# A change to a kernel

A Trainium2 kernel in raw Bass. Each change is traced through the code before it is run; then its result is given, and at the end why.

## The inputs

From the reference program:

~~~python
D_MODEL = 1024
BATCH = 1
SEQ = 256
DEPTH = 4
CHUNK = 64
N_MIXERS = 3
HEAD_DIM = 64
N_HEADS = D_MODEL // HEAD_DIM
FOX_BLOCK = 128
B_LEFT_CHUNKS = 8
REL_CLIP = 128
C_KV_HEADS = N_HEADS // 8
C_GROUP = N_HEADS // C_KV_HEADS
C_WINDOW = 128
C_LEFT_CHUNKS = C_WINDOW // CHUNK - 1
ROPE_THETA = 10000.0
D_FF = 2816
CONV_WIDTH = 3
PLE_DIM = 256
EPS = 1e-6
FORGET_BIAS = 4.0
N_A = (DEPTH + 2) // 3
N_B = (DEPTH + 1) // 3
N_C = DEPTH // 3
kernel_name = "hybrid_streaming_fox_relpos_swa_convffn"
_drawn_inputs = setup_inputs
def setup_inputs(seed: int = 0) -> dict:
    key = jax.random.key(seed)
    ks = jax.random.split(key, 24)
    f32 = jnp.float32
    D = D_MODEL
    nrm = lambda k, shape, s: jax.random.normal(k, shape, f32) * s
    gain = lambda k, shape: 1.0 + 0.05 * jax.random.normal(k, shape, f32)
    c_cols = D + 2 * C_KV_HEADS * HEAD_DIM
    return {
        "x": nrm(ks[0], (BATCH, SEQ, D), 1.0),
        "p": nrm(ks[1], (DEPTH, BATCH, SEQ, PLE_DIM), 1.0),
        "attn_norm": gain(ks[2], (DEPTH, D)),
        "w_in_a": nrm(ks[3], (N_A, D, 3 * D + N_HEADS), D ** -0.5),
        "b_f": FORGET_BIAS + 0.5 * jax.random.normal(ks[4], (N_A, N_HEADS), f32),
        "qn_a": gain(ks[5], (N_A, HEAD_DIM)),
        "kn_a": gain(ks[6], (N_A, HEAD_DIM)),
        "w_in_b": nrm(ks[7], (N_B, D, 3 * D), D ** -0.5),
        "rel_bias": nrm(ks[8], (N_B, 2 * REL_CLIP + 1, N_HEADS), 0.5),
        "qn_b": gain(ks[9], (N_B, HEAD_DIM)),
        "kn_b": gain(ks[10], (N_B, HEAD_DIM)),
        "w_in_c": nrm(ks[11], (N_C, D, c_cols), D ** -0.5),
        "sinks": nrm(ks[12], (N_C, N_HEADS), 0.5),
        "qn_c": gain(ks[13], (N_C, HEAD_DIM)),
        "kn_c": gain(ks[14], (N_C, HEAD_DIM)),
        "w_o": nrm(ks[15], (DEPTH, D, D), D ** -0.5),
        "ffn_norm": gain(ks[16], (DEPTH, D)),
        "w_up": nrm(ks[17], (DEPTH, D, 2 * D_FF), D ** -0.5),
        "conv_w": nrm(ks[18], (DEPTH, CONV_WIDTH, 2 * D_FF), CONV_WIDTH ** -0.5),
        "conv_b": nrm(ks[19], (DEPTH, 2 * D_FF), 0.01),
        "w_down": nrm(ks[20], (DEPTH, D_FF, D), D_FF ** -0.5),
        "ple_norm": gain(ks[21], (DEPTH, D)),
        "w_ple_gate": nrm(ks[22], (DEPTH, D, D), D ** -0.5),
        "w_ple_proj": nrm(ks[23], (DEPTH, PLE_DIM, D), PLE_DIM ** -0.5),
    }
def setup_inputs(seed=0):
    import zlib
    import numpy as np
    out = dict(_drawn_inputs(seed))
    spreads = {}
    factors = {'qn_a': 3.612,
     'kn_a': 4.14,
     'qn_b': 8.0,
     'kn_b': 8.0,
     'sinks': 8.0,
     'qn_c': 8.0,
     'kn_c': 8.0,
     'conv_b': 4.768,
     'ple_norm': 3.917}
    for name, (base, spread) in spreads.items():
        noise = np.random.default_rng([zlib.crc32(name.encode()), seed]).standard_normal(out[name].shape)
        drawn = base * np.exp(spread * noise) if base else spread * noise
        out[name] = __import__('jax').numpy.asarray(drawn.astype(out[name].dtype))
    for name, factor in factors.items():
        out[name] = (out[name] * factor).astype(out[name].dtype)
    return out
~~~

## The kernel

This version passes the check below. Parts that the changes do not touch are left out, as marked.

~~~python
from contextlib import ExitStack
import concourse.bass as bass
from concourse import mybir
import numpy as np
F32 = mybir.dt.float32
F32R = mybir.dt.float32r
ALU = mybir.AluOpType
ACT = mybir.ActivationFunctionType
AX = mybir.AxisListType
P = 128
D = 1024
SEQ = 256
DEPTH = 4
TT = SEQ // P
KC = D // P
HEADS = 16
HD = 64
D_FF = 2816
FC = D_FF // P
PLE = 256
EPS = 1e-6
CHUNK = 64
BIG = 1.0e30
FOX, REL, SWA = 0, 1, 2
MIXER = [i % 3 for i in range(DEPTH)]
UNIT = 2048
HALF = UNIT // 2
RING = 4
RAW = 4
IN_UNITS = {FOX: 12, REL: 12, SWA: 5}
ROW_UNITS = 4
DOWN_UNITS = FC // 2
DOWN_TAIL = 3
FIRST_IN, FIRST_O, FIRST_PLE, FIRST_UP, FIRST_DOWN, FIRST_GATE = [], [], [], [], [], []
_u = 0
for _m in MIXER:
    FIRST_IN.append(_u)
    FIRST_O.append(_u + IN_UNITS[_m])
    FIRST_PLE.append(FIRST_O[-1] + ROW_UNITS)
    FIRST_UP.append(FIRST_PLE[-1] + 1)
    FIRST_DOWN.append(FIRST_UP[-1] + FC)
    FIRST_GATE.append(FIRST_DOWN[-1] + DOWN_UNITS)
    _u = FIRST_GATE[-1] + ROW_UNITS
UNITS = _u
BLOCKS = {
    FOX: [("q", 0, 2), ("k", 0, 2), ("q", 1, 2), ("k", 1, 2), ("v", 0, 2), ("v", 1, 2)],
    REL: [("q", 0, 2), ("k", 0, 2), ("q", 1, 2), ("k", 1, 2), ("v", 0, 2), ("v", 1, 2)],
    SWA: [("kv", 0, 1), ("q", 0, 2), ("q", 1, 2)],
}
SEQUENCE = {m: [(0, 0), (1, 0), (0, 1), (1, 1)] + [(i, t) for i in range(2, len(b)) for t in range(TT)]
            for m, b in BLOCKS.items()}
FIRST_BLOCK = [sum(len(BLOCKS[m]) for m in MIXER[:i]) for i in range(DEPTH)]
ITEMS = {m: [s for s in SEQUENCE[m] if b[s[0]][0] != "v"] for m, b in BLOCKS.items()}
VS = {m: [s for s in SEQUENCE[m] if "v" in b[s[0]][0]] for m, b in BLOCKS.items()}
FIRST_ITEM = [sum(len(ITEMS[m]) for m in MIXER[:i]) for i in range(DEPTH)]
FIRST_V = [sum(len(VS[m]) for m in MIXER[:i]) for i in range(DEPTH)]
C_MASKF, C_MASKW, C_MASKB, C_SEL, C_COS, C_SIN, C_END = np.cumsum([0, SEQ, SEQ, 64, HEADS, 64, 128]).tolist()
S_GAIN, S_SINK, S_END = np.cumsum([0, DEPTH * 2 * HD, HEADS]).tolist()
CUM_LO = 32
PAIRS = HEADS // 2
LAG = {FOX: 1, REL: 1, SWA: 2}
EARLY_PIECES = {FOX: 8, REL: 8, SWA: 3}
STEP_PIECES = {FOX: {0: (8, 9), 1: (10, 11), 2: (12,), 3: (13,), 4: (14,), 5: (15,)}, SWA: {0: (3,)}}
STEP_PIECES[REL] = STEP_PIECES[FOX]
ITEMS_AFTER_PIECE = {FOX: {1: (2,), 3: (3,), 6: (4,), 7: (5,)}, SWA: {0: (2,), 1: (3,)}}
ITEMS_AFTER_PIECE[REL] = ITEMS_AFTER_PIECE[FOX]
STEP_ITEMS = {FOX: {1: (6, 7)}, REL: {1: (6, 7)}, SWA: {2: (4,), 3: (5,)}}
RSTD_ORDER = {FOX: range(8), REL: range(8), SWA: (0, 2, 1, 3, 4, 5)}
STEP_O = {FOX: {6: ((0, 0),), 7: ((1, 0),), 8: ((0, 1), (1, 1))},
          SWA: {6: ((0, 0),), 8: ((1, 0), (0, 1)), 9: ((1, 1),), 10: ((2, 0),)}}
STEP_O[REL] = STEP_O[FOX]
O_TAIL = {FOX: ((2, 0), (2, 1), (3, 0), (3, 1)), SWA: ((2, 1), (3, 0), (3, 1))}
O_TAIL[REL] = O_TAIL[FOX]
BEFORE_STEP_V = {FOX: {2: (1,)}, REL: {2: (1,)}, SWA: {}}
STEP_V = {FOX: {1: (0,), 4: (2,), 5: (3,)}, SWA: {}}
STEP_V[REL] = STEP_V[FOX]
STEP_SPLITS = {FOX: {1: (16,), 2: (17, 18), 3: (19,), 4: (20,), 5: (21,), 6: (22,), 7: (23,)},
               SWA: {3: (4,), 4: (5,), 5: (6,), 6: (7,), 7: (8,), 8: (9,)}}
STEP_SPLITS[REL] = STEP_SPLITS[FOX]
LAST_UNIT = [u for L in range(DEPTH) for u in (FIRST_PLE[L] - 1, FIRST_GATE[L] - 1, FIRST_GATE[L] + ROW_UNITS - 1)]
def last_block(m):
    return len(BLOCKS[m]) - 1
def item_heads(m, block):
    return 2 if BLOCKS[m][block][0] == "kv" else 8
def pieces(m):
    return [(i, g, t) for i in range(2, len(BLOCKS[m])) for g in range(BLOCKS[m][i][2]) for t in range(TT)]
class Chain:
    def __init__(self, engine, sem):
        self.engine, self.sem, self.n = engine, sem, 0
    def inc(self, ins):
        ins.then_inc(self.sem, 1)
        self.n += 1
    def wait(self):
        self.engine.wait_ge(self.sem, self.n)
def over_units(engine, first, count, body, peel=False):
    turns = count // RING
    def call(j, i):
        u = first + j
        half = lambda q: ((2 * u + q) % RAW, (2 * u + q) // RAW + 1 + (0 if i is None else i * (2 * RING // RAW)))
        body(u if i is None else i * RING + u, u % RING, half, j if i is None else i * RING + j)
    for j in range(RING if peel else 0):
        call(j, None)
    with engine.Fori(int(peel), turns) as i:
        for j in range(RING):
            call(j, i)
    for j in range(turns * RING, count):
        call(j, None)
def half_of(u):
    return lambda q: ((2 * u + q) % RAW, (2 * u + q) // RAW + 1)
def trunk(nc, weights, x_in, p_in, gains, gain0_in, smalls, gainT_in, bf_in, conv, wf_in, rel_in, ident_in, consts_in, out):
    with ExitStack() as ctx:
        sb = lambda name, shape, dt=F32, c=ctx: c.enter_context(nc.sbuf_tensor(name, shape, dt))
        sem = lambda name: ctx.enter_context(nc.semaphore(name))
        w_raw = sb("w_raw", [P, RAW, HALF])
        w_hi = sb("w_hi", [P, RING, UNIT], F32R)
        w_lo = sb("w_lo", [P, RING, UNIT], F32R)
        x = sb("x", [P, TT, D])
        tok = sb("tok", [P, TT, D])
        hT = sb("hT", [P, KC, 2, SEQ], F32R)
        hT_hi, hT_lo = hT[:, :, 0, :], hT[:, :, 1, :]
        gain = sb("gain", [P, D])
        ident = sb("ident", [P, P])
        consts = sb("consts", [P, C_END])
        small = sb("small", [P, S_END])
        nsink = sb("nsink", [P, HEADS])
        gainT = sb("gainT", [P, DEPTH, 2])
        gain0 = sb("gain0", [P, KC])
        conv_sb = sb("conv_sb", [P, DEPTH, FC, 8])
        wf_raw = sb("wf_raw", [P, 2, KC, HEADS])
        wf_hi = sb("wf_hi", [P, 2, KC, HEADS], F32R)
        wf_lo = sb("wf_lo", [P, 2, KC, HEADS], F32R)
        p_hi = sb("p_hi", [P, 2, SEQ], F32R)
        p_lo = sb("p_lo", [P, 2, SEQ], F32R)
        ssq = sb("ssq", [P, TT, 2])
        rstd = sb("rstd", [P, TT])
        hsum = sb("hsum", [P, 4, 8])
        hrstd = sb("hrstd", [P, 2, 8])
        neghalf = sb("neghalf", [P, 8])
        nmax = sb("nmax", [P, 2, HEADS])
        den = sb("den", [P, 2, HEADS])
        esink = sb("esink", [P, 2, HEADS])
        bf = sb("bf", [HEADS, 2])
        sel = sb("sel", [P, HEADS], F32R)
        cum = sb("cum", [P, SEQ], F32R)
        with ExitStack() as ffn:
            gT_hi = sb("gT_hi", [P, FC, SEQ], F32R, ffn)
            gT_lo = sb("gT_lo", [P, FC, SEQ], F32R, ffn)
            gate_c = sb("gate_c", [P, 2, SEQ], F32, ffn)
            up_c = sb("up_c", [P, 2, SEQ], F32, ffn)
            cross_c = sb("cross_c", [P, 2, SEQ], F32, ffn)
            both_c = sb("both_c", [P, 2, SEQ], F32, ffn)
            pp = sb("pp", [P, TT, D], F32, ffn)
        with ExitStack() as early:
            sb("unused", [P, 20 * SEQ], F32, early)
            p_late = sb("p_late", [P, 2, SEQ], F32, early)
        qT_hi = sb("qT_hi", [P, HEADS // 2, SEQ], F32R)
        qT_lo = sb("qT_lo", [P, HEADS // 2, SEQ], F32R)
        kT_hi = sb("kT_hi", [P, HEADS // 2, SEQ], F32R)
        kT_lo = sb("kT_lo", [P, HEADS // 2, SEQ], F32R)
        v_hi = sb("v_hi", [P, TT, D], F32R)
        v_lo = sb("v_lo", [P, TT, D], F32R)
        pT_hi = sb("pT_hi", [P, 2, 2, 3 * P], F32R)
        pT_lo = sb("pT_lo", [P, 2, 2, 3 * P], F32R)
        qn = sb("qn", [P, 3, 512])
        with ExitStack() as only_fox:
            fz = sb("fz", [HEADS, SEQ], F32, only_fox)
            fe = sb("fe", [HEADS, SEQ], F32, only_fox)
            fmin = sb("fmin", [HEADS, SEQ], F32, only_fox)
        with ExitStack() as only_swa:
            rope_c = sb("rope_c", [P, 512], F32, only_swa)
            rope_s = sb("rope_s", [P, 2, 512], F32, only_swa)
            qr = sb("qr", [P, TT, HEADS], F32, only_swa)
            rtab = sb("rtab", [P, 2, 2, TT, HD], F32, only_swa)
        with ExitStack() as only_rel:
            rel = sb("rel", [P, 2, 2, SEQ], F32, only_rel)
            p_end = sb("p_end", [P, 2, SEQ], F32, only_rel)
        def p_raw(L):
            return p_late[:] if MIXER[L] == SWA else p_end[:]
        tok_row = tok[:].rearrange("p t d -> p (t d)")
        SC = {FOX: 4, REL: 4, SWA: 6}
# ... lines 181 to 183 left out
        def sc(m, h):
            slot = h % SC[m]
            return sc_tok[:, slot, :] if slot < 4 else sc_gain[:, slot - 4, :]
        psum = ctx.enter_context(nc.psum_tensor("bank", [P, 8, 512], F32))
# ... lines 188 to 197 left out
        def in_bank(i, t):
            return acc[2 * t + i] if i < 2 else acc[2 + t] if i == 3 else acc[t]
        def item_bank(m, i):
            if m == SWA and i >= 4:
                return acc[i - 4]
            return aux[i - 2] if 2 <= i < 4 else aux[2 + i % 2]
        def rstd_count(L, i):
            return FIRST_ITEM[L] + RSTD_ORDER[MIXER[L]].index(i) + 1
        def value_bank(pair):
            return aux[2 + pair % 2]
        def pt_bank(h):
            return acc[2 + h % 2]
        def up_banks(L, slot):
            b = 4 + 2 * ((slot - FIRST_UP[L]) % 2)
            return psum[:, b:b + 2, :]
        o_banks = [acc[0], acc[1], aux[0], aux[1]]
        ple_banks = [aux[2], aux[3], acc[2], acc[3]]
        def row_bank(n, t, b):
            return (o_banks if n % 3 == 1 else acc)[2 * t + b]
# ... lines 217 to 236 left out
        ssq_ready = sem("ssq_ready")
        rstd_ready = sem("rstd_ready")
        tok_ready = sem("tok_ready")
        tr_done = sem("tr_done")
# ... lines 241 to 299 left out
        def wait_tile(engine, update, t, b):
            if b == 0:
                engine.wait_ge(half_done, 2 * update + t + 1)
            elif t == 0:
                engine.wait_ge(tile_done, update + 1)
            else:
                engine.wait_ge(unit_used, LAST_UNIT[update] + 1)
        def wait_block(engine, L, i, t):
            if t == 0:
                engine.wait_ge(in_done, FIRST_BLOCK[L] + i + 1)
            else:
                engine.wait_ge(unit_used, FIRST_IN[L] + sum(b[2] for b in BLOCKS[MIXER[L]][:i + 1]))
        def group(L, name):
            return {"o": range(FIRST_O[L], FIRST_O[L] + ROW_UNITS),
                    "down": range(FIRST_GATE[L] - DOWN_TAIL, FIRST_GATE[L]),
                    "gate": range(FIRST_GATE[L], FIRST_GATE[L] + ROW_UNITS)}[name]
        def item_cols(m, n):
            return item_heads(m, ITEMS[m][n][0]) * HD
        def item_place(m, n):
            kind, c, _ = BLOCKS[m][ITEMS[m][n][0]]
            return ((qT_hi, qT_lo) if kind == "q" else (kT_hi, kT_lo)) + (4 * c, 2 if kind == "kv" else 4)
        def item_gain(L, i):
            which = 0 if BLOCKS[MIXER[L]][ITEMS[MIXER[L]][i][0]][0] == "q" else 1
            return gainT[:, L, which:which + 1]
# ... lines 324 to 349 left out
        def _(act):
            own = Chain(act, act_own)
            def split_hi(u, slot, half, first=False, halves=(0, 1)):
                for q in halves:
                    raw, loads = half(q)
                    act.wait_ge(raw_landed[raw], loads * 16)
                    if not first and q == halves[0]:
                        act.wait_ge(unit_used, u - (RING - 1))
                    nc.scalar.activation(w_hi[:, slot, q * HALF:(q + 1) * HALF], w_raw[:, raw, :], ACT.Copy).then_inc(hi_ready, 1)
            def split_next(u):
                if u + RING < UNITS:
                    split_hi(u + RING, u % RING, half_of(u + RING))
            def split_half(first, j):
                u = first + j // 2 + RING
                split_hi(u, u % RING, half_of(u), halves=(j % 2,))
            def later(half):
                return lambda q: (half(q)[0], half(q)[1] + 2 * RING // RAW)
            def split_looped(u, slot, half, k):
                split_hi(u + RING, slot, later(half))
            def square(n, t):
                for b in range(2):
                    c = slice(b * 512, (b + 1) * 512)
                    if n:
                        act.wait_ge(x_ready, 4 * (n - 1) + 2 * t + b + 1)
                    elif b == 0:
                        act.wait_ge(x_landed[t], 16)
                    ins = nc.scalar.activation(tok[:, t, c], x[:, t, c], ACT.Square, scale=D ** -0.5,
                                               accum_out=ssq[:, t, b:b + 1])
                ins.then_inc(ssq_ready, 1)
            def round_hT(n, t):
# ... lines 380 to 392 left out
            def sigmoids(L, t):
                for b in range(2):
                    wait_tile(act, 3 * L + 2, t, b)
                    nc.scalar.activation(tok[:, t, b * 512:(b + 1) * 512], acc[2 * t + b][:, :],
                                         ACT.Sigmoid).then_inc(sg_ready, 1)
# ... lines 398 to 432 left out
            for L in range(DEPTH):
                m = MIXER[L]
                item0, v0 = FIRST_ITEM[L], FIRST_V[L]
                def copy_items(*items):
                    for i in items:
                        n = item0 + i
                        act.wait_ge(qk_tr, n + 1)
                        hi, _, c, k = item_place(m, i)
                        t = ITEMS[m][i][1]
                        nc.scalar.activation(hi[:, c:c + k, t * P:(t + 1) * P],
                                             item_bank(m, i)[:, 0:k * P].rearrange("p (c s) -> p c s", c=k),
                                             ACT.Copy, scale=1.0 if m == SWA else item_gain(L, i)).then_inc(qkT_hi_ready, 1)
# ... lines 445 to 461 left out
                def evacuate_v(j):
                    blk, t = VS[m][j]
                    c = BLOCKS[m][blk][1]
                    wait_block(act, L, blk, t)
                    nc.scalar.activation(v_hi[:, t, c * 512:(c + 1) * 512], in_bank(blk, t)[:, :], ACT.Copy).then_inc(v_hi_ready, 1)
                def gate_logs():
                    act.wait_ge(f_z, L // 3 + 1)
                    own.inc(nc.scalar.activation(fe[:], fz[:], ACT.Abs))
                    own.wait()
                    own.inc(nc.scalar.activation(fe[:], fe[:], ACT.Exp, scale=-1.0))
                    own.wait()
                    nc.scalar.activation(fe[:], fe[:], ACT.Ln, bias=1.0).then_inc(f_ln, 1)
                def round_cum():
                    act.wait_ge(cum_sum, L // 3 + 1)
                    act.wait_ge(cum_zero, 1)
                    nc.scalar.activation(cum[HD:HD + HEADS, :], fz[:], ACT.Copy)
                    nc.scalar.activation(cum[0:HEADS, :], fz[:], ACT.Copy).then_inc(cum_hi_ready, 1)
# ... lines 479 to 537 left out
                def sink_exps(pair):
                    act.wait_ge(esum_ready, pair + 1)
                    hs = slice(2 * pair, 2 * pair + 2)
                    nc.scalar.activation(esink[:, :, hs], esink[:, :, hs], ACT.Exp).then_inc(esink_ready, 1)
                def round_pT(h):
                    g = HEADS * L + h
                    pair = h // 2
                    act.wait_ge(pt_done, g + 1)
                    if PAIRS * L + pair >= 2:
                        act.wait_ge(pv_done, PAIRS * L + pair - 1)
                    nc.scalar.activation(pT_hi[:, pair % 2, h % 2, :], pt_bank(h)[:, 0:3 * P], ACT.Copy).then_inc(pt_hi_ready, 1)
                def round_o(pair):
                    act.wait_ge(pv_done, PAIRS * L + pair + 1)
                    if m != SWA:
                        act.wait_ge(unit_used, FIRST_IN[L] + (11 if pair < 4 else 12))
                    else:
                        act.wait_ge(unit_used, FIRST_IN[L] + 5)
                    for e in range(2):
                        r = slice(e * HD, (e + 1) * HD)
                        ins = nc.scalar.activation(hT_hi[r, pair, :], value_bank(pair)[r, e * SEQ:(e + 1) * SEQ], ACT.Copy)
                    ins.then_inc(o_hi_ready, 1)
                for s in range(PAIRS + LAG[m] + 2):
# ... lines 560 to 589 left out
                    if s == PAIRS + 1:
                        split_next(FIRST_O[L])
                n1 = 3 * L + 1
                split_next(FIRST_O[L] + 1)
                split_next(FIRST_O[L] + 2)
                square(n1, 0)
                square(n1, 1)
                act.wait_ge(ple_first, L + 1)
                for b in range(2):
                    nc.scalar.activation(pp[:, 0, b * 512:(b + 1) * 512], ple_banks[b][:, :], ACT.Copy).then_inc(pp_first, 1)
                round_hT(n1, 0)
                split_half(FIRST_O[L] + 3, 0)
                round_hT(n1, 1)
                split_half(FIRST_O[L] + 3, 1)
                split_next(FIRST_PLE[L])
                def silu(b, count):
                    act.wait_ge(conv_done, count)
                    nc.scalar.activation(gate_c[:, b, :], gate_c[:, b, :], ACT.Silu).then_inc(silu_done, 1)
                def round_g(b, count, k):
                    act.wait_ge(prod_done, count)
                    nc.scalar.activation(gT_hi[:, k, :], gate_c[:, b, :], ACT.Copy).then_inc(gT_hi_ready, 1)
# ... lines 611 to 645 left out
        def _(dve):
            own = Chain(dve, dve_own)
            def split_lo(u, slot, half, halves=(0, 1)):
                for q in halves:
                    dve.wait_ge(hi_ready, u * 2 + (q + 1))
                    cols = slice(q * HALF, (q + 1) * HALF)
                    nc.vector.tensor_tensor(w_lo[:, slot, cols], w_raw[:, half(q)[0], :], w_hi[:, slot, cols].bitcast(F32),
                                            ALU.subtract).then_inc(lo_ready, 1)
            def split_next(u):
                if u + RING < UNITS:
                    split_lo(u + RING, u % RING, half_of(u + RING))
            def split_half(first, j):
                u = first + j // 2 + RING
                split_lo(u, u % RING, half_of(u), halves=(j % 2,))
            def split_looped(u, slot, half, k):
                split_lo(u + RING, slot, half)
            def add_tile(n, t):
                for b in range(2):
                    c = slice(b * 512, (b + 1) * 512)
                    wait_tile(dve, n - 1, t, b)
                    nc.vector.tensor_tensor(x[:, t, c], x[:, t, c], row_bank(n, t, b)[:, :], ALU.add).then_inc(x_ready, 1)
            def add_gated(L, t):
                for b in range(2):
                    c = slice(b * 512, (b + 1) * 512)
                    dve.wait_ge(sg_ready, 4 * L + 2 * t + b + 1)
                    if t == 0 and b == 0:
                        dve.wait_ge(pp_first, 2 * (L + 1))
                        dve.wait_ge(pp_second, 2 * (L + 1))
                    own.inc(nc.vector.tensor_tensor(tok[:, t, c], tok[:, t, c], pp[:, t, c], ALU.mult))
                    own.wait()
                    nc.vector.tensor_tensor(x[:, t, c], x[:, t, c], tok[:, t, c], ALU.add).then_inc(x_ready, 1)
            def normalise(n, t):
                dve.wait_ge(rstd_ready, 2 * n + t + 1)
                if n:
                    dve.wait_ge(gain_landed, 16 * n)
                for b in range(2):
                    c = slice(b * 512, (b + 1) * 512)
                    if n == 0:
                        nc.vector.tensor_scalar(tok[:, t, c], x[:, t, c], rstd[:, t:t + 1], None, ALU.mult).then_inc(tok_ready, 1)
                        continue
                    nc.vector.scalar_tensor_tensor(tok[:, t, c], x[:, t, c], rstd[:, t:t + 1], gain[:, c],
                                                   ALU.mult, ALU.mult).then_inc(tok_ready, 1)
            def rest_hT(n, t, parts=(0, 1)):
                for b in parts:
                    dve.wait_ge(hT_hi_ready, 4 * n + 2 * t + b + 1)
                    if n == 0:
                        for k in range(4 * b, 4 * b + 4):
                            part = (slice(None), k, slice(t * P, (t + 1) * P))
                            ins = nc.vector.scalar_tensor_tensor(hT_lo[part], row_bank(0, t, b)[:, (k - 4 * b) * P:(k - 4 * b + 1) * P],
                                                                 gain0[:, k:k + 1], hT_hi[part].bitcast(F32), ALU.mult, ALU.subtract)
                        ins.then_inc(hT_ready, 1)
                        continue
                    part = (slice(None), slice(4 * b, 4 * b + 4), slice(t * P, (t + 1) * P))
                    nc.vector.tensor_tensor(hT_lo[part], row_bank(n, t, b)[:, :].rearrange("p (c s) -> p c s", c=4),
                                            hT_hi[part].bitcast(F32), ALU.subtract).then_inc(hT_ready, 1)
            def norm(n, units, add, between=None):
                units = list(units)
                add(0)
                if n % 3 == 0:
                    split_half(units[0], 0)
                    normalise(n, 0)
                    split_half(units[0], 1)
                    split_half(units[1], 0)
                    rest_hT(n, 0)
                    split_half(units[1], 1)
                    add(1)
                    split_next(units[-2])
                else:
                    normalise(n, 0)
                    for u in units[:-2]:
                        split_next(u)
                    rest_hT(n, 0)
                    split_next(units[-2])
                    add(1)
                if between:
                    split_next(units[-1])
                    normalise(n, 1)
                    between()
                    rest_hT(n, 1)
                else:
                    normalise(n, 1)
                    split_next(units[-1])
                    rest_hT(n, 1)
            dve.wait_ge(x_landed[0], 16)
            normalise(0, 0)
            dve.wait_ge(gain0_landed, 16)
            for b in range(2):
                split_lo(0, 0, half_of(0), halves=(b,))
                rest_hT(0, 0, parts=(b,))
            split_lo(1, 1, half_of(1))
            dve.wait_ge(x_landed[1], 16)
            normalise(0, 1)
            split_lo(2, 2, half_of(2))
            rest_hT(0, 1)
            split_lo(3, 3, half_of(3))
            dve.wait_ge(wf_hi_ready, 1)
            nc.vector.tensor_tensor(wf_lo[:], wf_raw[:], wf_hi[:].bitcast(F32), ALU.subtract).then_inc(wf_ready, 1)
            for L in range(DEPTH):
                m = MIXER[L]
                item0, v0 = FIRST_ITEM[L], FIRST_V[L]
                def sum_item(i):
                    n, cols = item0 + i, item_cols(m, i)
                    dve.wait_ge(sq_ready, n + 1)
                    if i >= 4:
                        dve.wait_ge(hrstd_ready, rstd_count(L, i - 4))
                    elif item0:
                        dve.wait_ge(hrstd_ready, item0)
                    nc.vector.reduce_sum(hsum[:, n % 4, 0:cols // HD],
                                         sq[:, 0:cols].rearrange("p (h d) -> p h d", d=HD),
                                         axis=AX.X).then_inc(hsum_ready, 1)
                def turn_item(i):
# ... lines 757 to 768 left out
                        dve.wait_ge(qn_ready, n - 1)
                    halves = lambda a: a.rearrange("p (h a d) -> p h a d", a=2, d=HD // 2)
                    src, dst, table = halves(qn[:, n % 3, 0:cols]), halves(rope_s[:, i % 2, 0:cols]), rtab[:, which, 1, t, :]
                    for a in range(2):
                        ins = nc.vector.tensor_tensor(dst[:, :, a, :], src[:, :, 1 - a, :],
                                                      table[:, (1 - a) * HD // 2:(2 - a) * HD // 2].unsqueeze(1)
                                                      .to_broadcast([P, heads, HD // 2]), ALU.mult)
                    ins.then_inc(rope_s_ready, 1)
                def rest_items(*items):
                    for i in items:
                        n = item0 + i
                        dve.wait_ge(qkT_hi_ready, n + 1)
                        hi, lo, c, k = item_place(m, i)
                        t = ITEMS[m][i][1]
                        part = (slice(None), slice(c, c + k), slice(t * P, (t + 1) * P))
                        src = item_bank(m, i)[:, 0:k * P].rearrange("p (c s) -> p c s", c=k)
                        if m == SWA:
                            ins = nc.vector.tensor_tensor(lo[part], src, hi[part].bitcast(F32), ALU.subtract)
                        else:
                            ins = nc.vector.scalar_tensor_tensor(lo[part], src, item_gain(L, i), hi[part].bitcast(F32),
                                                                 ALU.mult, ALU.subtract)
                        ins.then_inc(qkT_ready, 1)
                def rest_v(j):
                    blk, t = VS[m][j]
                    kind, c, _ = BLOCKS[m][blk]
                    src = in_bank(blk, t)
                    dve.wait_ge(v_hi_ready, v0 + j + 1)
                    if kind == "v":
                        cols = slice(c * 512, (c + 1) * 512)
                        ins = nc.vector.tensor_tensor(v_lo[:, t, cols], src[:, :], v_hi[:, t, cols].bitcast(F32), ALU.subtract)
                    else:
                        for twice in range(2):
                            at = lambda a: a[:, t, 0:256].rearrange("p (h c d) -> p h c d", c=2, d=HD)[:, :, twice, :]
                            ins = nc.vector.tensor_tensor(at(v_lo), src[:, P:2 * P].rearrange("p (h d) -> p h d", d=HD),
                                                          at(v_hi).bitcast(F32), ALU.subtract)
                    ins.then_inc(v_ready, 1)
                def gate_in():
                    k = L // 3
                    dve.wait_ge(f_done, k + 1)
                    nc.vector.tensor_scalar(fz[:], aux[1][0:HEADS, 0:SEQ], bf[:, k:k + 1], None, ALU.add).then_inc(f_z, 1)
                def gate_sum():
                    k = L // 3
                    own.inc(nc.vector.tensor_scalar(fmin[:], fz[:], 0.0, None, ALU.min))
                    own.wait()
                    dve.wait_ge(f_ln, k + 1)
                    nc.vector.tensor_tensor_scan(fz[:], fmin[:], fe[:], 0.0, ALU.add, ALU.subtract).then_inc(cum_sum, 1)
                def rest_cum():
                    dve.wait_ge(cum_hi_ready, L // 3 + 1)
                    for r in (HD + CUM_LO, CUM_LO):
                        ins = nc.vector.tensor_tensor(cum[r:r + HEADS, :], fz[:], cum[0:HEADS, :].bitcast(F32), ALU.subtract)
                    ins.then_inc(cum_ready, 1)
                first = FIRST_IN[L]
                if m == SWA:
                    sum_item(0)
                    rest_v(0)
                    sum_item(1)
                    turn_item(0)
                    turn_item(1)
                    split_half(first, 0)
                    sum_item(2)
                    rest_v(1)
                    split_half(first, 1)
                    turn_item(2)
                    sum_item(3)
                    turn_item(3)
                    rest_items(0, 1)
                    split_next(first + 1)
                    rest_items(2, 3)
                else:
                    sum_item(0)
                    sum_item(1)
                    split_next(first)
                    sum_item(2)
                    split_next(first + 1)
                    split_next(first + 2)
                    sum_item(3)
                    split_next(first + 3)
                    rest_items(0)
                    if m == FOX:
                        gate_in()
                    rest_items(1)
                    if m == FOX:
                        gate_sum()
                        rest_items(2)
                        sum_item(4)
                        rest_cum()
                        sum_item(5)
                        split_next(first + 4)
                    else:
                        split_next(first + 4)
                        rest_items(2)
                        sum_item(4)
                        sum_item(5)
                    split_next(first + 5)
                    rest_items(3)
                    split_next(first + 6)
                    sum_item(6)
                    rest_items(4)
                    sum_item(7)
                    split_next(first + 7)
                    rest_items(5)
                def mask_scores(h):
                    g = HEADS * L + h
                    dve.wait_ge(s_done, g + 1)
                    if h >= SC[m]:
                        dve.wait_ge(pt_done, g - SC[m] + 1)
                    if m == REL:
                        dve.wait_ge(bias_ready, h // 2 + 1)
                    for qb in range(2):
                        c0, c1 = (0, P) if qb == 0 else (P, 3 * P)
                        table = rel[:, (h // 2) % 2, h % 2, :] if m == REL else maskF if m == FOX else maskW
                        nc.vector.tensor_tensor_reduce(out=sc(m, h)[:, c0:c1], in0=aux[h % 2][:, qb * SEQ:qb * SEQ + c1 - c0],
                                                       in1=table[:, P * (1 - qb):SEQ], scale=-1.0 if m == REL else 1.0,
                                                       scalar=-3.0e38 if m == SWA else 3.0e38, op0=ALU.add,
                                                       op1=ALU.max if m == SWA else ALU.min,
                                                       accum_out=nmax[:, qb, h:h + 1]).then_inc(s_min, 1)
                def sink_sums(pair):
                    hs = slice(2 * pair, 2 * pair + 2)
                    dve.wait_ge(s_min, 2 * (HEADS * L + 2 * pair + 2))
                    dve.wait_ge(hrstd_ready, item0 + (4 if pair < 4 else 6))
                    own.inc(nc.vector.tensor_tensor(nmax[:, :, hs], nmax[:, :, hs], qr[:, :, hs], ALU.mult))
                    own.wait()
                    nc.vector.scalar_tensor_tensor(nmax[:, :, hs], nmax[:, :, hs], -1.0,
                                                   nsink[:, hs].unsqueeze(1).to_broadcast([P, 2, 2]),
                                                   ALU.mult, ALU.min).then_inc(max_ready, 1)
                    dve.wait_ge(max_ready, pair + 1)
                    nc.vector.tensor_tensor(esink[:, :, hs], nmax[:, :, hs], sink[:, hs].unsqueeze(1).to_broadcast([P, 2, 2]),
                                            ALU.add).then_inc(esum_ready, 1)
                def invert_sums(h):
                    dve.wait_ge(p_ready, 2 * (HEADS * L + h + 1))
                    nc.vector.reciprocal(den[:, :, h:h + 1], den[:, :, h:h + 1]).then_inc(rden_ready, 1)
                def invert_with_sinks(pair):
                    hs = slice(2 * pair, 2 * pair + 2)
                    dve.wait_ge(p_ready, 2 * (HEADS * L + 2 * pair + 2))
                    dve.wait_ge(esink_ready, pair + 1)
                    own.inc(nc.vector.tensor_tensor(den[:, :, hs], den[:, :, hs], esink[:, :, hs], ALU.add))
                    own.wait()
                    nc.vector.reciprocal(den[:, :, hs], den[:, :, hs]).then_inc(rden_ready, 2)
                def rest_pT(h):
                    pair = h // 2
                    dve.wait_ge(pt_hi_ready, HEADS * L + h + 1)
                    nc.vector.tensor_tensor(pT_lo[:, pair % 2, h % 2, :], pt_bank(h)[:, 0:3 * P],
                                            pT_hi[:, pair % 2, h % 2, :].bitcast(F32), ALU.subtract).then_inc(pt_ready, 1)
                def rest_o(pair):
                    dve.wait_ge(o_hi_ready, PAIRS * L + pair + 1)
                    for e in range(2):
                        r = slice(e * HD, (e + 1) * HD)
                        ins = nc.vector.tensor_tensor(hT_lo[r, pair, :], value_bank(pair)[r, e * SEQ:(e + 1) * SEQ],
                                                      hT_hi[r, pair, :].bitcast(F32), ALU.subtract)
                    ins.then_inc(o_ready, 1)
                if m == SWA:
                    dve.wait_ge(sink_ready, 1)
                for s in range(PAIRS + LAG[m] + 2):
                    for j in BEFORE_STEP_V[m].get(s, ()):
                        rest_v(j)
                    if s < PAIRS:
                        mask_scores(2 * s)
                        mask_scores(2 * s + 1)
                        if m == SWA:
                            sink_sums(s)
                    if m == SWA:
                        if LAG[m] <= s < PAIRS + LAG[m]:
                            rest_pT(2 * (s - LAG[m]))
                            rest_pT(2 * (s - LAG[m]) + 1)
                        rest_items(*STEP_ITEMS[m].get(s, ()))
                        if 1 <= s < 4:
                            invert_with_sinks(s - 1)
                        if s >= LAG[m] + 2:
                            rest_o(s - LAG[m] - 2)
                    else:
                        for j in STEP_SPLITS[m].get(s - 1, ()):
                            split_half(first, j)
                    if m != SWA and s < PAIRS:
                        invert_sums(2 * s)
                        invert_sums(2 * s + 1)
                    if m == SWA:
                        for j in STEP_SPLITS[m].get(s - 1, ()):
                            split_half(first, j)
                        if 3 <= s < PAIRS:
                            invert_with_sinks(s)
                    else:
                        if s >= LAG[m] + 2:
                            rest_o(s - LAG[m] - 2)
                        for j in STEP_V[m].get(s, ()):
                            rest_v(j)
                        if LAG[m] <= s < PAIRS + LAG[m]:
                            rest_pT(2 * (s - LAG[m]))
                            rest_pT(2 * (s - LAG[m]) + 1)
                    if m != SWA:
                        rest_items(*STEP_ITEMS[m].get(s, ()))
                    if m == SWA and s < 2:
                        sum_item(4 + s)
                        turn_item(4 + s)
                    if s == PAIRS + 1:
                        dve.wait_ge(ps_hi, L + 1)
                        nc.vector.tensor_tensor(p_lo[:], p_raw(L), p_hi[:].bitcast(F32), ALU.subtract).then_inc(ps_ready, 1)
                        split_next(FIRST_O[L])
                n1 = 3 * L + 1
                split_next(FIRST_O[L] + 1)
                split_half(FIRST_O[L] + 2, 0)
                add_tile(n1, 0)
                split_half(FIRST_O[L] + 2, 1)
                add_tile(n1, 1)
                normalise(n1, 0)
                normalise(n1, 1)
                rest_hT(n1, 0)
                split_half(FIRST_O[L] + 3, 0)
                rest_hT(n1, 1)
                split_half(FIRST_O[L] + 3, 1)
                dve.wait_ge(unit_used, FIRST_PLE[L] + 1)
                for b in range(2):
                    nc.vector.tensor_copy(pp[:, 1, b * 512:(b + 1) * 512], ple_banks[2 + b][:, :]).then_inc(pp_second, 1)
                split_next(FIRST_PLE[L])
                def up_unit(u, slot, half, k):
                    b = slot % 2
                    c = conv_sb[:, L, k, :]
                    dve.wait_ge(cross_out, k + (FC * L + 1))
                    if not isinstance(k, int) or FC * L + k >= 1:
                        dve.wait_ge(conv_done, k + FC * L)
                    nc.vector.tensor_tensor(both_c[:], up_banks(L, slot)[:, :, 0:SEQ], cross_c[:], ALU.add).then_inc(up_sum, 1)
                    if not isinstance(k, int) or k:
                        split_lo(u + (RING - 1), (slot - 1) % RING, lambda q: ((half(q)[0] - 2) % RAW, None), halves=(1,))
                    dve.wait_ge(conv_first, k * 2 + (2 * FC * L + 2))
                    for tap in (1, 0):
                        lag = 2 - tap
                        for side, buf in ((0, gate_c), (1, up_c)):
                            if tap == 0:
                                dve.wait_ge(conv_tap, k * 2 + (2 * FC * L + side + 1))
                            ins = nc.vector.scalar_tensor_tensor(
                                buf[:, b, lag:SEQ], both_c[:, side, 0:SEQ - lag],
                                c[:, 4 * side + tap:4 * side + tap + 1], buf[:, b, lag:SEQ], ALU.mult, ALU.add)
                            if tap == 1:
                                ins.then_inc(conv_tap, 1)
                    ins.then_inc(conv_done, 1)
                    split_lo(u + RING, slot, half, halves=(0,))
                if L == 0:
                    dve.wait_ge(conv_landed, 16)
                over_units(dve, FIRST_UP[L], FC, up_unit, peel=True)
                split_half(FIRST_UP[L], 2 * FC - 1)
                over_units(dve, FIRST_DOWN[L], DOWN_UNITS - DOWN_TAIL, split_looped)
                norm(3 * L + 2, group(L, "down"), lambda t: add_tile(3 * L + 2, t))
                if L + 1 < DEPTH:
                    norm(3 * L + 3, group(L, "gate"), lambda t: add_gated(L, t))
                else:
                    add_gated(L, 0)
                    add_gated(L, 1)
        @block.gpsimd
        def _(pool):
            own = Chain(pool, pool_own)
            def load_gain(n):
                pool.wait_ge(tok_ready, 4 * n)
                pool.dma_start(gain[:], bass.AP(gains.tensor, n * D, [[0, P], [1, D]])).then_inc(gain_landed, 16)
            def load_bias(pair):
                pool.dma_start(rel[:, pair % 2, :, :], rel_in[:, 2 * pair:2 * pair + 2, :]).then_inc(rel_landed[pair % 2], 16)
            def rsqrt(dst, src, width, done):
                own.inc(nc.gpsimd.tensor_scalar(src, src, EPS, None, ALU.add))
                own.wait()
                nc.gpsimd.tensor_tensor(dst, src, neghalf[:, 0:width], ALU.pow).then_inc(done, 1)
            def norm_rstd(n):
                for t in range(TT):
                    pool.wait_ge(ssq_ready, 2 * n + t + 1)
                    own.inc(nc.gpsimd.tensor_tensor(ssq[:, t, 0:1], ssq[:, t, 0:1], ssq[:, t, 1:2], ALU.add))
                    own.wait()
                    rsqrt(rstd[:, t:t + 1], ssq[:, t, 0:1], 1, rstd_ready)
            own.inc(nc.gpsimd.memset(neghalf[:], -0.5))
            own.wait()
            norm_rstd(0)
            pool.dma_start(p_raw(0), p_in[0]).then_inc(p_landed, 16)
            pool.dma_start(wf_raw[:], wf_in).then_inc(wf_landed, 16)
            pool.dma_start(gainT[:], gainT_in).then_inc(small_landed, 16)
            pool.dma_start(bf[:], bf_in).then_inc(small_landed, 16)
            nc.gpsimd.memset(cum[:].bitcast(F32), 0.0).then_inc(cum_zero, 1)
            pool.dma_start(small[:], bass.AP(smalls.tensor, 0, [[0, P], [1, S_END]])).then_inc(small_landed, 16)
            pool.wait_ge(small_landed, 48)
            for L in range(DEPTH):
                if MIXER[L] != SWA:
                    nc.gpsimd.tensor_scalar(gainT[:, L, 0:1], gainT[:, L, 0:1], HD ** -0.5 if MIXER[L] == REL else -(HD ** -0.5),
                                            None, ALU.mult).then_inc(gainT_ready, 1)
            own.inc(nc.gpsimd.tensor_scalar(hgain[:, :, 0, :], hgain[:, :, 0, :], HD ** -0.5, None, ALU.mult))
            own.wait()
            for L in range(DEPTH):
                m = MIXER[L]
                item0 = FIRST_ITEM[L]
                if L:
                    pool.wait_ge(unit_used, FIRST_GATE[L - 1])
                    pool.dma_start(p_raw(L), p_in[L]).then_inc(p_landed, 16)
                    norm_rstd(3 * L)
                    pool.wait_ge(x_ready, 12 * L)
                if m != SWA:
                    load_gain(3 * L + 1)
                if m == REL:
                    load_bias(0)
                    load_bias(1)
                if m == SWA:
                    for which in range(2):
                        for table, a in ((cos.unsqueeze(2).to_broadcast([P, TT, 2, HD // 2]), 0), (sin, 1)):
                            own.inc(nc.gpsimd.tensor_tensor(
                                rtab[:, which, a, :, :].rearrange("p t (a d) -> p t a d", a=2),
                                table,
                                hgain[:, L, which, :].rearrange("p (a d) -> p a d", a=2).unsqueeze(1).to_broadcast([P, TT, 2, HD // 2]),
                                ALU.mult))
                    own.wait()
                def item_rstd(i):
                    n, heads = item0 + i, item_heads(m, ITEMS[m][i][0])
                    blk, t = ITEMS[m][i]
                    kind, c, _ = BLOCKS[m][blk]
                    pool.wait_ge(hsum_ready, n + 1)
                    into = qr[:, t, 8 * c:8 * c + 8] if m == SWA and kind == "q" else hrstd[:, n % 2, 0:heads]
                    rsqrt(into, hsum[:, n % 4, 0:heads], heads, hrstd_ready)
                def scale_item(i):
                    n, heads = item0 + i, item_heads(m, ITEMS[m][i][0])
                    item = qn[:, n % 3, 0:heads * HD].rearrange("p (h d) -> p h d", d=HD)
                    pool.wait_ge(raw_ready, n + 1)
                    pool.wait_ge(hrstd_ready, n + 1)
                    nc.gpsimd.tensor_tensor(item, item, hrstd[:, n % 2, 0:heads].unsqueeze(2).to_broadcast([P, heads, HD]),
                                            ALU.mult).then_inc(qn_ready, 1)
                def turn_item(i):
                    n, heads = item0 + i, item_heads(m, ITEMS[m][i][0])
                    blk, t = ITEMS[m][i]
                    which = 0 if BLOCKS[m][blk][0] == "q" else 1
                    cols = heads * HD
                    pool.wait_ge(raw_ready, n + 1)
                    if which:
                        pool.wait_ge(qn_scaled, i // 2 + 1)
                    own.inc(nc.gpsimd.tensor_tensor(rope_c[:, 0:cols].rearrange("p (h d) -> p h d", d=HD),
                                                    qn[:, n % 3, 0:cols].rearrange("p (h d) -> p h d", d=HD),
                                                    rtab[:, which, 0, t, :].unsqueeze(1).to_broadcast([P, heads, HD]), ALU.mult))
                    own.wait()
                    pool.wait_ge(rope_s_ready, i + 1)
                    copies = item_place(m, i)[3] * P // cols
                    part = lambda a: a.rearrange("p (h d) -> p h d", d=HD).unsqueeze(2).to_broadcast([P, heads, copies, HD])
                    nc.gpsimd.tensor_tensor(qn[:, n % 3, 0:copies * cols].rearrange("p (h c d) -> p h c d", c=copies, d=HD),
                                            part(rope_c[:, 0:cols]), part(rope_s[:, i % 2, 0:cols]), ALU.add).then_inc(qn_ready, 1)
                    pool.wait_ge(qn_ready, n + 1)
                def prepare_bias(pair):
                    pool.wait_ge(rel_landed[pair % 2], 16 * (pair // 2 + 1))
                    r = rel[:, pair % 2, :, SEQ - CHUNK:SEQ]
                    nc.gpsimd.tensor_tensor(r, r, maskB.unsqueeze(1).to_broadcast([P, 2, CHUNK]), ALU.add).then_inc(bias_ready, 1)
                def normalise_p(h):
                    pool.wait_ge(rden_ready, HEADS * L + h + 1)
                    for c, qb in ((slice(0, P), 0), (slice(P, 3 * P), 1)):
                        nc.gpsimd.tensor_scalar(sc(m, h)[:, c], sc(m, h)[:, c], den[:, qb, h:h + 1], 1.0,
                                                ALU.mult, ALU.mult).then_inc(pn_ready, 1)
                if m == SWA:
                    item_rstd(0)
                    turn_item(0)
                    turn_item(1)
                    item_rstd(2)
                    turn_item(2)
                    turn_item(3)
                    item_rstd(1)
                    item_rstd(3)
                else:
                    for i in range(len(ITEMS[m])):
                        if i == 1 and L == 0:
                            pool.dma_start(consts[:], consts_in).then_inc(consts_landed, 16)
                        if i == 4 and L == 0:
                            pool.dma_start(conv_sb[:], conv).then_inc(conv_landed, 16)
                        if i == 6 and m == REL:
                            prepare_bias(0)
                            prepare_bias(1)
                        item_rstd(i)
                        scale_item(i)
# ... lines 1132 to 1151 left out
                def up_unit(u, slot, half, k):
                    b = slot % 2
                    pool.wait_ge(silu_done, k + (FC * L + 1))
                    nc.gpsimd.tensor_tensor(gate_c[:, b, :], gate_c[:, b, :], up_c[:, b, :], ALU.mult).then_inc(prod_done, 1)
                    pool.wait_ge(gT_hi_ready, k + (FC * L + 1))
                    nc.gpsimd.tensor_tensor(gT_lo[:, k, :], gate_c[:, b, :], gT_hi[:, k, :].bitcast(F32), ALU.subtract).then_inc(gT_ready, 1)
                over_units(pool, FIRST_UP[L], FC, up_unit)
                norm_rstd(3 * L + 2)
# ... lines 1160 to 1163 left out
            def three(out_ap, l_hi, l_lo, r_hi, r_lo, start, stop):
                nc.tensor.matmul(out_ap, l_hi, r_hi, start=start, stop=False, skip_group_check=True)
                nc.tensor.matmul(out_ap, l_hi, r_lo, start=False, stop=False, skip_group_check=True)
                return nc.tensor.matmul(out_ap, l_lo, r_hi, start=False, stop=stop, skip_group_check=True)
            def transpose_tok(n, t):
                for b in range(2):
                    pe.wait_ge(tok_ready, 4 * n + 2 * t + b + 1)
                    for c in range(4):
                        k = 4 * b + c
                        last = nc.tensor.transpose(row_bank(n, t, b)[:, c * P:(c + 1) * P],
                                                   tok[:, t, k * P:(k + 1) * P], ident[:])
                    last.then_inc(tr_done, 1)
# ... lines 1176 to 1202 left out
            def wait_unit(u):
                pe.wait_ge(lo_ready, u * 2 + 2)
            def second_pass(first, ks, count, left_hi, left_lo, next_norm):
                for k in ks:
                    if k == ks[-1] and next_norm is not None:
                        transpose_tok(next_norm, 0)
                    rows = last_rows_unit if k == ks[-1] else rows_unit
                    rows(first, k, count, 1, left_hi, left_lo, acc).then_inc(unit_used, 1)
# ... lines 1211 to 1435 left out
def in_units(w, order=None):
    w = w.reshape(KC, P, w.shape[1])
    out = []
    if w.shape[2] % 512:
        out.append(w[:, :, -256:].transpose(1, 0, 2).reshape(P, UNIT))
    for c in order or range(0, w.shape[2] - 511, 512):
        for g in range(2):
            out.append(w[4 * g:4 * g + 4, :, c:c + 512].transpose(1, 0, 2).reshape(P, UNIT))
    return out
def row_units(w):
    w = w.reshape(w.shape[0] // (2 * P), 2, P, D)
    return [a.transpose(1, 0, 2).reshape(P, UNIT) for a in w]
def up_units(w):
    w = w.reshape(KC, P, 2, FC, P)
    return [w[:, :, :, j].transpose(1, 0, 2, 3).reshape(P, UNIT) for j in range(FC)]
# ... lines 1451 to 1467 left out
def kernel(**inputs):
# ... lines 1469 to 1482 left out
    arrays = {
# ... lines 1484 to 1489 left out
        "gainT_in": np.tile(np.stack(heads).transpose(2, 0, 1), (2, 1, 1)),
# ... lines 1491 to 1499 left out
    args = {k: nc.dram_tensor(k, val.shape, F32, kind="ExternalInput").ap() for k, val in arrays.items()}
    out = nc.dram_tensor("out", (SEQ, D), F32, kind="ExternalOutput").ap()
# ... lines 1502 to 1505 left out
~~~

## The check

Each version is built for the chip and then run in the instruction-level simulator with its race detector on. The run must end, and the outputs must be finite and agree with the reference within bounds. A version can fail by a data race, a semaphore race, a deadlock, NaN or inf, wrong values, a read of memory that it has not written, or a refusal by the build. The simulator fills memory that was never written with NaN and refuses most reads of bytes that still belong to an earlier tile.

## Change 1, to the kernel above

~~~diff
--- before.py
+++ after.py
@@ -75,7 +75,7 @@
 STEP_V = {FOX: {1: (0,), 4: (2,), 5: (3,)}, SWA: {}}
 STEP_V[REL] = STEP_V[FOX]
 STEP_SPLITS = {FOX: {1: (16,), 2: (17, 18), 3: (19,), 4: (20,), 5: (21,), 6: (22,), 7: (23,)},
-               SWA: {3: (4,), 4: (5,), 5: (6,), 6: (7,), 7: (8,), 8: (9,)}}
+               SWA: {3: (4,), 4: (5,), 6: (6,), 7: (7,), 9: (8,), 10: (9,)}}
 STEP_SPLITS[REL] = STEP_SPLITS[FOX]
 LAST_UNIT = [u for L in range(DEPTH) for u in (FIRST_PLE[L] - 1, FIRST_GATE[L] - 1, FIRST_GATE[L] + ROW_UNITS - 1)]
 def last_block(m):
@@ -865,8 +865,6 @@
                     sum_item(6)
                     rest_items(4)
                     sum_item(7)
-                    split_next(first + 7)
-                    rest_items(5)
                 def mask_scores(h):
                     g = HEADS * L + h
                     dve.wait_ge(s_done, g + 1)
@@ -924,6 +922,9 @@
                     if s < PAIRS:
                         mask_scores(2 * s)
                         mask_scores(2 * s + 1)
+                        if m != SWA and s == 0:
+                            split_next(first + 7)
+                            rest_items(5)
                         if m == SWA:
                             sink_sums(s)
                     if m == SWA:
@@ -972,8 +973,8 @@
                 normalise(n1, 0)
                 normalise(n1, 1)
                 rest_hT(n1, 0)
+                rest_hT(n1, 1)
                 split_half(FIRST_O[L] + 3, 0)
-                rest_hT(n1, 1)
                 split_half(FIRST_O[L] + 3, 1)
                 dve.wait_ge(unit_used, FIRST_PLE[L] + 1)
                 for b in range(2):
@@ -1027,9 +1028,9 @@
             def norm_rstd(n):
                 for t in range(TT):
                     pool.wait_ge(ssq_ready, 2 * n + t + 1)
-                    own.inc(nc.gpsimd.tensor_tensor(ssq[:, t, 0:1], ssq[:, t, 0:1], ssq[:, t, 1:2], ALU.add))
+                    own.inc(nc.gpsimd.scalar_tensor_tensor(ssq[:, t, 0:1], ssq[:, t, 0:1], EPS, ssq[:, t, 1:2], ALU.add, ALU.add))
                     own.wait()
-                    rsqrt(rstd[:, t:t + 1], ssq[:, t, 0:1], 1, rstd_ready)
+                    nc.gpsimd.tensor_tensor(rstd[:, t:t + 1], ssq[:, t, 0:1], neghalf[:, 0:1], ALU.pow).then_inc(rstd_ready, 1)
             own.inc(nc.gpsimd.memset(neghalf[:], -0.5))
             own.wait()
             norm_rstd(0)
~~~

### Trace

1. The hunks, in order.
   - `STEP_SPLITS[SWA]` moves halves 6 to 9 to steps 6, 7, 9 and 10. It touches `w_hi`, `w_lo`, `w_raw`, `hi_ready` and `lo_ready`.
   - For FOX and REL, `split_next(first + 7)` and `rest_items(5)` leave the preamble.
   - Both reappear at step 0 behind `mask_scores(0)` and `mask_scores(1)`. `rest_items(5)` touches `qT_lo`, aux[3] and `qkT_ready`; `split_next(first + 7)` touches `w_lo` and `lo_ready`.
   - `rest_hT(n1, 1)` goes ahead of a `split_half`. It touches `hT_lo` and `hT_ready`; the `split_half` touches `w_lo` and `lo_ready`.
   - `norm_rstd` folds EPS into a `scalar_tensor_tensor` on gpsimd. It touches `ssq`, `rstd` and `rstd_ready`.

2. SWA step numbers. The loop has PAIRS + LAG + 2 = 8 + 2 + 2 = 12 steps, 0 to 11. The vector engine reads `STEP_SPLITS[m].get(s - 1, ())`, so j = 4, 5, 6, 7, 8, 9 fall at s = 4, 5, 7, 8, 10, 11. None is dropped. With `u = first + j // 2 + RING`, j = 4, 5 is unit first+6, j = 6, 7 is first+7, and j = 8, 9 is first+8. IN_UNITS is 5, so first+8 is FIRST_O+3.

3. Does anything else split between those steps? `if s == PAIRS + 1:` is s = 9 and calls `split_next(FIRST_O[L])`, unit first+5+4 = first+9. Before the change j = 9 reached the vector engine at s = 9, ahead of that call. Now unit first+9 is split at s = 9 and unit first+8 at s = 10 and 11. The order of units is reversed, while every wait counts units in order.

4. Values of `lo_ready`, with U = first+8. After j = 7 it is 2U. At s = 9, `split_lo(U+1)` adds two and makes it 2U+2. The tensor engine's `wait_unit(U)` is `pe.wait_ge(lo_ready, u * 2 + 2)`, that is 2U+2. It is therefore met with unit U's `w_lo` not yet written.

5. Could the vector engine block at s = 9 instead? The second half of U+1 waits `hi_ready` >= 2U+4. The scalar engine's step loop lines are partly left out; its `split_next(FIRST_O[L])` is printed at the end of s = 9. If it takes table entry s in step s, it has 2U+1 after j = 8, 2U+3 after unit U+1, and 2U+4 after j = 9 at s = 10. That last split needs `raw_landed` for U and `unit_used` >= U-3, both earlier work. `rest_pT` and `rest_o(5)` precede the vector engine's wait, so pairs 6 and 7 can proceed. The printed lines show no cycle.

6. Does another wait save the tensor engine's read of unit U? O_TAIL holds (3,0) and (3,1), which use pairs 6 and 7. `rest_o(7)` is issued at s = 11, but in the SWA branch it stands before `split_half(first, 9)`. Even a wait on `o_ready` for pair 7 leaves the write of `w_lo[:, slot, HALF:]` behind it. The body of `o_piece` is left out, but its unit wait is satisfied early and `o_ready` comes too soon. The write and the matmul read are unordered.

7. The raw ring has the same exposure. Unit U+2 reuses U's raw slots, (2u+q) % 4, and a reload gated by `lo_ready` would be released by unit U+1's increments. The load queue's lines are left out, so this stays a possibility.

8. The FOX/REL move. Item 5 is q block 1 at t = 1, which feeds pairs 4 to 7; heads 0 and 1 need items 0 to 3. Unit first+11 serves pieces 14 and 15, at steps 4 and 5. `score_pair`'s wait is left out, but on data needs the move has room.

9. The `rest_hT` move. The scalar engine issues `round_hT(n1, 1)` after its half 0 split without any printed need of the vector half. `lo_ready` order is kept, because both halves still follow one another.

10. The gpsimd hunk computes (ssq0 + EPS) + ssq1, then pow −0.5. `own.wait()` still stands between the two instructions, and all operands are SBUF. The Trainium skill does not say whether Pool takes this instruction form. Values agree up to rounding.

11. Weighing: layer 2 reverses units U and U+1 on counting semaphores, and on the printed vector order this holds on every schedule. The forecast is an unordered `w_lo` write and matmul read. A hang through the omitted lines is second, and a build refusal of the Pool instruction third.

Verdict before the run: it fails with a data race (chance of passing: 6 in 100).

### Result

The version was refused by the build.

~~~text
ValueError: I-6418: Engine Pool is invalid for TensorScalarPtr instruction. Must be DVE. A scalar_tensor_tensor runs only on the Vector engine (DVE), and the compiler refuses the program. Use nc.vector.scalar_tensor_tensor
  line 1503, in kernel: trunk(nc, out=out, **args)
  line 1016, in trunk: @block.gpsimd
  line 1036, in _: norm_rstd(0)
  line 1031, in norm_rstd: own.inc(nc.gpsimd.scalar_tensor_tensor(ssq[:, t, 0:1], ssq[:, t, 0:1], EPS, ssq[:, t, 1:2], ALU.add, ALU.add))
~~~

## Trying a fix

The message names line 1031, in `norm_rstd`: the Pool engine is invalid for the instruction built by `nc.gpsimd.scalar_tensor_tensor(...)`, which runs only on the Vector engine. The change introduced that line when it folded EPS into the sum of the two `ssq` columns. The traceback reaches it through `norm_rstd(0)` at line 1036, the first call, so every later call would meet the same refusal. A repair has to supply one Pool instruction that adds both `ssq[:, t, 1:2]` and EPS. `normalise_p` already runs `nc.gpsimd.tensor_scalar` with a per-partition operand first and an immediate second, and the second `ssq` column is such an operand. Moving the sum to the Vector engine would need new waits between the engines. No other printed gpsimd line uses the refused form.

~~~diff
--- before.py
+++ after.py
@@ -1029,5 +1029,5 @@
                 for t in range(TT):
                     pool.wait_ge(ssq_ready, 2 * n + t + 1)
-                    own.inc(nc.gpsimd.scalar_tensor_tensor(ssq[:, t, 0:1], ssq[:, t, 0:1], EPS, ssq[:, t, 1:2], ALU.add, ALU.add))
+                    own.inc(nc.gpsimd.tensor_scalar(ssq[:, t, 0:1], ssq[:, t, 0:1], ssq[:, t, 1:2], EPS, ALU.add, ALU.add))
                     own.wait()
                     nc.gpsimd.tensor_tensor(rstd[:, t:t + 1], ssq[:, t, 0:1], neghalf[:, 0:1], ALU.pow).then_inc(rstd_ready, 1)
~~~

The build should accept the line, whose operand form `normalise_p` already uses on Pool. The sum is (ssq0 + ssq1) + EPS, and `own.wait()` still orders it before the pow. The refusal hid the fault of steps 3 to 6, which this patch leaves: in layer 2, unit first+9 is split at s = 9, before unit first+8 at s = 10 and 11. A race on `w_lo` or on the raw ring, or a deadlock, is the likely result. Chance of passing: 6 in 100.

The patched version failed with a data race.

~~~text
RaceCondition: Single-core race (core 0)
READ(w_raw) without proper synchronization with prior op WRITE(w_raw) that updates raw_landed0 to 960, but this READ only waited on raw_landed0 >= 944. The prior op is SDMA packets on HWDGE queue of SP (qSPDynamicHW) engines 0,1,2,3,4,5,6,7,8,9,10,11,12,13,14,15 (#240 on engine 0).
Prior Instruction I-74 :  SP DMACopy out=[dt.float32@w_raw_set:[[4096, 128], [1, 1024]], R64[SP_bcreg0_lo:SP_bcreg0_hi]] in=[dt.float32@weights_set:R[SP_tmp_72][[1024, 128], [1, 1024]], R64[SP_bcreg0_lo:SP_bcreg0_hi]] queue=qSPDynamicHW mode=Copy oob_is_err=True cce_op=AluOpType.bypass single_packet=False ant_dge_precooked=True  update:S[raw_landed0]+=16
[cut]
~~~

### A second try, on top of the first

The refusal is gone, and the SWA fault that it hid now shows. `raw_landed0` >= 944 is load 59 of raw slot 0, which is half 232: unit 116, half 0. Layer 2 has FIRST_IN 108, so unit 116 is first+8. The write that brings the count to 960 is load 60, half 236, unit 118. Unit 117 is split at s = 9, but half 8 now reaches the vector engine at s = 10. Unit 117's increments are counted as unit 116's, and the reload, likely gated by `lo_ready`, starts while slot 0 is still to be read; the message is cut before it names the reader. The keys 9 and 10 set it off. A repair must put halves 8 and 9 before `split_next(FIRST_O[L])` on both engines. Key 8 does so and leaves the `p_lo` block in place.

~~~diff
--- before.py
+++ after.py
@@ -76,5 +76,5 @@
 STEP_V[REL] = STEP_V[FOX]
 STEP_SPLITS = {FOX: {1: (16,), 2: (17, 18), 3: (19,), 4: (20,), 5: (21,), 6: (22,), 7: (23,)},
-               SWA: {3: (4,), 4: (5,), 6: (6,), 7: (7,), 9: (8,), 10: (9,)}}
+               SWA: {3: (4,), 4: (5,), 6: (6,), 7: (7,), 8: (8, 9)}}
 STEP_SPLITS[REL] = STEP_SPLITS[FOX]
 LAST_UNIT = [u for L in range(DEPTH) for u in (FIRST_PLE[L] - 1, FIRST_GATE[L] - 1, FIRST_GATE[L] + ROW_UNITS - 1)]
~~~

The vector engine now splits halves 8 and 9 at s = 9, before unit 117 at the end of that step, so `hi_ready` and `lo_ready` count units in order again. No count total changes. Halves 6 and 7 stay delayed to s = 7 and 8, ahead of the piece at step 10 that uses unit 115. The run reached layer 2, so the FOX and REL moves held there. The left-out scalar and tensor lines remain the main risk. Chance of passing: 88 in 100.

The patched version passed the check.

The run confirms the patched version under the check; it was not run on a chip. The patch cures both faults and adds no wait. EPS stays folded into one Pool instruction. What it gives up is the delay of halves 8 and 9 past s = 9. The first hunk alone got past the build. Two sentences of the tries ask for more than a repair needs. The old pair of Pool instructions would also meet the refusal, so one instruction is needed only to keep the fold. Putting `split_next(FIRST_O[L])` behind halves 8 and 9 on both engines would also restore the order of the counts; that was not tried. That `lo_ready` gates the reload remains a guess at left-out lines.

## Why change 1 failed

The deciding rule comes from the build's message: a `scalar_tensor_tensor` runs only on the Vector engine. Its operands play no part. Before the change `norm_rstd` used a `tensor_tensor` and the `tensor_scalar` in `rsqrt`, forms that Pool accepts. The refusal comes while the program is built, so none of the changed ordering had been run.

The first try showed a second fault. Its rule: a wait for at least a count does not tell whose increments filled it. Where only such counts order the engines, units must be split in the order in which they are counted. Otherwise a later unit's increments can fill the count, and a reload that waits for it, as the left-out load lines likely do, is released while the earlier unit's raw half is still to be read. Before the change, half 9 reached the vector engine at s = 9, ahead of `split_next(FIRST_O[L])` in the same step, and that order kept the counts true.

On a chip. The build refuses this version, so no program exists and nothing reaches a chip.

The trace in hindsight. Step 11 went wrong for the version as submitted: it forecast a data race, and the build refused the program. Step 10 left the deciding question open, and step 11 ranked a build refusal third, although a refusal precedes any race. The printed code gave a warning: every other printed `scalar_tensor_tensor` is issued through `nc.vector`, and the Pool compute instructions printed are only `tensor_tensor`, `tensor_scalar` and `memset`. That was evidence, not proof.

Steps 3 and 4 hold: they found the reversed order of units that the first try's run then bore out. The race reported was the one on the raw ring that step 7 called a possibility; the one on `w_lo`, which steps 4, 6 and 11 put first, was not reported by that run. The patched version keeps the moves of steps 8 and 9 and passes.

To carry over. When a change gives Pool an instruction form that the kernel did not use there, check first that Pool accepts that form, before tracing any ordering: `scalar_tensor_tensor` is accepted on the Vector engine only. A refusal hides what lies behind it, so a repair must also mend any reversed order of counted units that the trace has found.
